# A change to a kernel

A Trainium2 kernel in raw Bass. Each change is traced through the code before it is run; then its result is given, and at the end why.

## The inputs

From the reference program:

~~~python
D_MODEL = 1024
BATCH = 1
SEQ = 256
DEPTH = 1
HEAD_DIM = 64
BLK = 128
A_GROUPS = ((128, 1), (512, 4), (2048, 16))
A_HEADS = 4
B_Q_HEADS = 8
B_KV_HEADS = 2
B_WINDOW = 128
C_HEADS = 4
N_BRANCH = 3
NUM_BUCKETS = 32
MAX_DISTANCE = max(w for w, _ in A_GROUPS)
D_FF = 4 * D_MODEL
CONV_WIDTH = 3
EPS = 1e-6
A_WIDTH = A_HEADS * HEAD_DIM
B_WIDTH = B_Q_HEADS * HEAD_DIM
C_WIDTH = C_HEADS * HEAD_DIM
B_GROUP = B_Q_HEADS // B_KV_HEADS
N_A_GROUP_HEADS = len(A_GROUPS) * A_HEADS
N_BIAS_HEADS = N_A_GROUP_HEADS + B_Q_HEADS
A_QKV_COLS = 3 * N_A_GROUP_HEADS * HEAD_DIM
B_Q_COLS = B_WIDTH
B_KV_COLS = 2 * B_KV_HEADS * HEAD_DIM
C_QKV_COLS = 3 * C_WIDTH
GATE_COLS = N_BRANCH * D_MODEL
OFF_B_Q = A_QKV_COLS
OFF_B_KV = OFF_B_Q + B_Q_COLS
OFF_C = OFF_B_KV + B_KV_COLS
OFF_GATE = OFF_C + C_QKV_COLS
IN_COLS = OFF_GATE + GATE_COLS
SCALE = HEAD_DIM ** -0.5
DEPTH_2 = 2
NA_HEADS = 8
GQA_Q_HEADS = 8
GQA_KV_HEADS = 2
GRID_W = 64
NA_WIN_ROWS = 8
NA_WIN_COLS = 16
def setup_inputs(seed=0):
    out = dict(first_inputs(seed))
    for name, value in second_inputs(seed + 1).items():
        if name != "x":
            out[name + "_2"] = value
    return out
def setup_inputs(seed=0):
    import zlib
    import numpy as np
    out = dict(_drawn_inputs(seed))
    spreads = {}
    factors = {'sinks': 4.972,
     'conv_b': 3.249,
     'norm_mix_2': 8.0,
     'gate_bias_2': 8.0,
     'qk_norm_2': 8.0,
     'na_rpb_2': 6.713,
     'swa_sink_2': 8.0,
     'norm_ffn_2': 8.0}
    for name, (base, spread) in spreads.items():
        noise = np.random.default_rng([zlib.crc32(name.encode()), seed]).standard_normal(out[name].shape)
        drawn = base * np.exp(spread * noise) if base else spread * noise
        out[name] = __import__('jax').numpy.asarray(drawn.astype(out[name].dtype))
    for name, factor in factors.items():
        out[name] = (out[name] * factor).astype(out[name].dtype)
    return out
~~~

## The kernel

This version passes the check below. Parts that the changes do not touch are left out, as marked.

~~~python
from contextlib import ExitStack, contextmanager
import numpy as np
import concourse.bass as bass
from concourse import mybir
F32 = mybir.dt.float32
F32R = mybir.dt.float32r
BF16 = mybir.dt.bfloat16
U32 = mybir.dt.uint32
ACT = mybir.ActivationFunctionType
ALU = mybir.AluOpType
AX = mybir.AxisListType
P = 128
D = 1024
S = 256
TT = S // P
KC = D // P
# ... lines 17 to 22 left out
GW = KC * GC
HW = GW // 2
HC = KC // 2
SLOTS = 3
IN_QKV, IN_GATE, BR, WO = 15, 12, 4, 4
FF_BLOCKS = 32
TOK_1 = (6, 7, 8, 14)
G_GATE = IN_QKV
G_BR = IN_QKV + IN_GATE
G_WO = G_BR + BR
G_FF = G_WO + WO
G_LAYER = G_FF + FF_BLOCKS + FF_BLOCKS // 2
L_PROJ, L_GATE, L_PQ = 9, 8, 8
LG_GATE = L_PROJ
LG_BR = LG_GATE + L_GATE
LG_WO = LG_BR + BR
# ... lines 39 to 41 left out
GROUPS = G_LAYER + LAYERS * L_GROUPS
HALVES, L_HALVES = 2 * GROUPS, 2 * L_GROUPS
F_HALF, L_HALF = 2 * G_FF, 2 * G_LAYER
# ... lines 45 to 47 left out
VAR = 4
EW = 384
NB_BUCKETS = 32
# ... lines 51 to 56 stand in the diff
RPB_PAD = 2 * GRID_W - 1
NA_KK = 6
PH = 8
# ... lines 60 to 69 left out
C_ID, C_TURN, C_BM, C_NB, C_NA, C_SW, C_COS, C_SIN, C_IOTA, C_END = np.cumsum(
    [0, P, P, S, S, GRID_W, TT * S, TT * 32, TT * 32, TOPK]).tolist()
P_G1, P_G2, P_BG, P_CV, P_SK, P_POST, P_FPOST, P_END = np.cumsum(
    [0, KC, KC, 24, FF_BLOCKS * 8, B_H, D, D]).tolist()
Q_G, Q_BG, Q_SK, Q_QKN, Q_GF, Q_KEYS, Q_END = np.cumsum(
    [0, KC, 16, NQ, QKW, D, 2 * NKEY]).tolist()
def wait_alone(eng, sem, value, passed):
    eng.wait_ge(sem, value)
    eng.sem_inc(passed, 1)
class Chain:
    def __init__(self, eng, sem):
        self.eng, self.sem, self.base, self.n = eng, sem, 0, 0
# ... lines 82 to 84 left out
    def sync(self):
        self.eng.wait_ge(self.sem, self.base + self.n)
# ... lines 87 to 89 left out
    def restart(self):
        self.sync()
        self.eng.drain()
        self.eng.sem_clear(self.sem)
# ... lines 94 to 96 left out
        before = self.base + self.n
# ... lines 98 to 104 left out
def build(nc, x_in, wstream, consts, onehot, relb, par1, par2, rpb, experts, out):
    ctx = ExitStack()
    with ctx:
        def sb(name, shape, dt=F32):
            return ctx.enter_context(nc.sbuf_tensor(name, shape, dt))
        def sem(name):
            return ctx.enter_context(nc.semaphore(name))
# ... lines 112 to 117 left out
        CONST = sb("consts", [P, C_END])
# ... lines 119 to 125 left out
        ps = ctx.enter_context(nc.psum_tensor("ps", [P, 8 * 512], F32))
# ... lines 127 to 136 left out
        ident = CONST[:, C_ID:C_ID + P]
        turn = CONST[:, C_TURN:C_TURN + P]
        before = CONST[:, C_BM:C_BM + S]
# ... lines 140 to 143 left out
        O, w0 = carve(work, w0, TT, D)
# ... lines 145 to 201 left out
        def bank(b, n=1):
            return ps[:, b * 512:(b + n) * 512]
# ... lines 204 to 207 left out
        half_done = sem("half_done")
# ... lines 209 to 212 left out
        proj_taken = sem("proj_taken")
        lproj_taken = sem("layer_proj_taken")
# ... lines 215 to 225 left out
        pT_ready, pT_taken = sem("pT_ready"), sem("pT_taken")
        lscores_ready, llogits_ready, lprobs_ready = sem("layer_scores_ready"), sem("layer_logits_ready"), sem("layer_probs_ready")
        lpT_ready, lpT_taken = sem("layer_pT_ready"), sem("layer_pT_taken")
# ... lines 229 to 253 left out
        def norm_act(act, nm, src, l, ready=None, between=None, rows=False):
# ... lines 255 to 330 left out
        def split_hi(act, n, at=0):
# ... lines 332 to 334 left out
            if n >= SLOTS:
                act.wait_ge(half_done, base + n - SLOTS + 1)
            nc.scalar.activation(WH[:, n % SLOTS, :], W[:, n % SLOTS, :], ACT.Copy).then_inc(w_hi, 1)
        def split_lo(dve, n, at=0):
# ... lines 339 to 341 left out
        def split_pe(pe, n, at=0):
            base = 0 if isinstance(at, int) else at.halves
            pe.wait_ge(w_lo, base + n + 1)
            return WH[:, n % SLOTS, :], WL[:, n % SLOTS, :]
# ... lines 346 to 348 left out
        def product(out, stat, mov, start, stop):
            nc.tensor.matmul(out, stat[0], mov[0], start=start, stop=False)
            nc.tensor.matmul(out, stat[0], mov[1], start=False, stop=False)
            return nc.tensor.matmul(out, stat[1], mov[0], start=False, stop=stop)
        def cols(pair, at, n):
            return tuple(x[:, at:at + n] for x in pair)
        def feat(c, at, n):
            return FH[:, c, at:at + n], FL[:, c, at:at + n]
        def group_fm(pe, g, b, at=0, parts=(range(KC),), also=None):
            for h in range(2):
                w = split_pe(pe, 2 * g + h, at)
                for j, chunks in enumerate(parts):
                    for c in chunks:
                        if also and h == 0:
                            also(c)
                        ins = product(ps[:, (b + j) * 512 + h * S:(b + j) * 512 + (h + 1) * S], cols(w, c * P, P), feat(c, 0, S),
                                      c == chunks[0], c == chunks[-1])
                ins.then_inc(half_done, 1)
        def group_tok(pe, g, b, at=0, also=None):
            nc.tensor.matmul(bank(b), ZERO[:, 0:P], ZERO[:, :], start=True, stop=False)
            for h in range(2):
                w = split_pe(pe, 2 * g + h, at)
                for t in range(TT):
                    for c in range(h * HC, (h + 1) * HC):
                        if also and t == 0:
                            also(c)
                        ins = product(ps[:, b * 512 + t * GC:b * 512 + (t + 1) * GC], feat(c, t * P, P), cols(w, c % HC * GC, GC),
                                      False, c == KC - 1 and t == TT - 1)
                ins.then_inc(half_done, 1)
        class Attn:
            def __init__(self, low, scores, logits, probs, pTr, pTt, batches, fills):
                self.low, self.scores, self.logits, self.probs = low, scores, logits, probs
                self.pTr, self.pTt = pTr, pTt
                self.batches, self.fills = batches, fills
        class Batch:
            def __init__(self, at, fill, rows, width, q, col, kind, bias=None, sink=None):
                self.at, self.fill, self.rows, self.width, self.q, self.col = at, fill, rows, width, q, col
                self.kind, self.bias, self.sink = kind, bias, sink
                self.n = len(rows)
                self.wide = width + (sink is not None)
# ... lines 389 to 394 stand in the diff
        def scores_pe(pe, A, b, l=0):
            if b.at:
                pe.wait_ge(A.logits, l * A.batches + b.at)
            places = []
            for r, (pieces, _) in enumerate(b.rows):
# ... lines 400 to 403 left out
            for part in (0, HD):
                for p, at, q, k in places:
                    if p == part:
                        ins = nc.tensor.matmul(ps[:, at:at + k.shape[-1]], q, k, start=True, stop=True)
                if part == 0:
                    ins.then_inc(A.low, 1)
                    pe.wait_ge(A.low, l * A.batches + b.at + 1)
            ins.then_inc(A.scores, 1)
        def transposes_pe(pe, A, fill, sources, l, fills=None):
            for f in fills or range(-(-len(sources) // 4)):
                n = fill + f
                if n >= 2:
                    pe.wait_ge(A.pTt, l * A.fills + n - 1)
                for j, src in enumerate(sources[4 * f:4 * f + 4]):
                    ins = nc.tensor.transpose(ps[:, (4 + n % 2) * 512 + j * P:(4 + n % 2) * 512 + (j + 1) * P], src, ident)
                ins.then_inc(A.pTr, 1)
        def transposed_dve(dve, A, fill, count, dst, l, fills=None):
            for f in fills or range(-(-count // 4)):
                n, m = fill + f, min(4, count - 4 * f)
                dve.wait_ge(A.pTr, l * A.fills + n + 1)
                nc.vector.tensor_copy(dst[:, 4 * f * P:(4 * f + m) * P], ps[:, (4 + n % 2) * 512:(4 + n % 2) * 512 + m * P]).then_inc(A.pTt, 1)
        def probs_pe(pe, A, b, fills, l=0):
            per = b.width // P
            pe.wait_ge(A.probs, l * A.batches + b.at + 1)
            transposes_pe(pe, A, b.fill, [b.L[:, r, k * P:(k + 1) * P] for r in range(b.n) for k in range(per)], l, fills)
# ... lines 429 to 435 stand in the diff
                                           start=k == 0, stop=k == per - 1)
            ins.then_inc(A.pTr, 1)
        def logits_dve(dve, ch, A, b, l=0):
            if b.sink is not None:
                ch.step(nc.vector.tensor_copy(b.L[:, :, b.width:], b.sink.unsqueeze(2)))
            dve.wait_ge(A.scores, l * A.batches + b.at + 1)
            src, dst, bias = b.ps, b.L[:, :, 0:b.width], b.bias
            if len(bias.shape) == 3 and bias.shape[1] != b.n:
                src = ps[:, 0:b.n * b.width].rearrange("p (n w) -> p n w", n=bias.shape[1])
                dst = LG[b.turn][:, 0:b.n * b.width].rearrange("p (n w) -> p n w", n=bias.shape[1])
            ch.link(nc.vector.scalar_tensor_tensor(out=dst, in0=src, scalar=SCALE, in1=bias,
                                                   op0=ALU.mult, op1=ALU.add))
            nc.vector.tensor_reduce(negm[b.turn][:, 0:b.n], b.L, AX.X, ALU.max, negate=True).then_inc(A.logits, 1)
        def probs_act(act, A, b, half, l=0):
            if half == 0:
                act.wait_ge(A.logits, l * A.batches + b.at + 1)
# ... lines 452 to 456 left out
        def probs_dve(dve, ch, A, b, fills, l=0):
            transposed_dve(dve, A, b.fill, b.blocks, PT.rearrange("p k n -> p (k n)"), l, fills)
# ... lines 459 to 465 stand in the diff
                ch.sync()
                nc.vector.tensor_tensor(dst.rearrange("p (n d) -> p n d", n=b.n), src.rearrange("p (n d) -> p n d", n=b.n),
                                        view(rsum[b.turn], [1, b.n], [0, HD]), ALU.mult).then_inc(A.pTt, 1)
            else:
                nc.vector.tensor_copy(dst, src).then_inc(A.pTt, 1)
        beta, keeps = LG, HN
        def stick_act(act, A, b):
            act.wait_ge(A.scores, b.at + 1)
            n = b.n * b.width
            nc.scalar.activation(beta[b.turn][:, 0:n], ps[:, 0:n], ACT.Sigmoid, scale=SCALE)
            nc.scalar.activation(keeps[:, b.turn, 0:n], ps[:, 0:n], ACT.Sigmoid, scale=-SCALE).then_inc(A.logits, 1)
        def stick_dve(dve, ch, A, b):
# ... lines 478 to 489 left out
            ch.sync()
            b3 = beta[b.turn][:, 0:n].rearrange("p (n w) -> p n w", n=b.n)
# ... lines 492 to 523 stand in the diff
                base = 0 if isinstance(at, int) else at.halves
                dve.wait_ge(half_done, base + 2 * (g0 + g) + 2)
                b = 3 * (g % 2)
                dst = two(MT, g)
                tmp = PT.rearrange("p k n -> p (k n)")[:, (g % 2) * 1024:(g % 2) * 1024 + (n_br - 1) * 512]
                for j in range(n_br):
                    ins = nc.vector.tensor_tensor(dst if j == 0 else tmp[:, (j - 1) * 512:j * 512], bank(b + j),
                                                  two(GT[:, KC * j:KC * (j + 1), :], g), ALU.mult)
# ... lines 532 to 544 left out
            for g in range(BR):
                for n in range(2 * (g0 + g), 2 * (g0 + g) + 2):
# ... lines 547 to 552 left out
        def wo_pe(pe, gates, g0, l=0, at=0):
            done = 0 if isinstance(l, int) else l * BR + BR
            for g in range(WO):
                if g >= 2:
                    pe.wait_ge(wo_taken, g - 1 if isinstance(l, int) else l * (WO - 1) + WO + g - 1)
                else:
                    pe.wait_ge(*gates)
# ... lines 560 to 565 stand in the diff
        def half(tile3, c, h, sl):
            return tile3[HD * h:HD * (h + 1), c, sl]
        def rows_a(heads, q):
# ... lines 569 to 586 left out
        for q in range(TT):
            rows = [([(half(cqT, h // 2, h % 2, slice(q * P, (q + 1) * P)),
                       half(ckT, h // 2, h % 2, slice(0, (q + 1) * P)))],
# ... lines 590 to 595 stand in the diff
            order = []
# ... lines 597 to 604 stand in the diff
        batches2 = []
        for kind in range(2):
            for q in range(TT):
                rows = []
                for h in range(NQ):
# ... lines 610 to 618 left out
                else:
                    bias = view(CONST[:, C_SW + q * S:C_SW + q * S + S], [0, NQ], [1, S])
                    sink = PAR[:, Q_SK:Q_SK + NQ]
# ... lines 622 to 632 stand in the diff
        @block.sync
        def _(sp):
            sp.dma_start(X[:, :, :], x_in.rearrange("(t p) d -> p t d", p=P)).then_inc(x_loaded, 16)
# ... lines 636 to 647 left out
            sp.dma_start(out.rearrange("(t p) d -> p t d", p=P), X[:, :, :]).then_inc(out_stored, 16)
            sp.wait_ge(out_stored, 16)
        @block.gpsimd
# ... lines 651 to 660 stand in the diff
            with pool.Fori(0, LAYERS) as l:
                with pool.Fori(0, STEPS // 2) as i:
                    for b in range(2):
# ... lines 664 to 676 left out
        def _(pe):
# ... lines 678 to 680 left out
            for v in range(VAR):
                ins = nc.tensor.matmul(bank(4 + v)[0:20, 0:EW], relb_sb[0:NB_BUCKETS + 1, :],
# ... lines 683 to 689 left out
            for what in order1:
                if what == "G":
                    if g >= 2:
                        pe.wait_ge(proj_taken, g - 1)
                    token_major = g in TOK_1
                    if g == 11:
                        b = (6 + g % 2) * 512
                        for h in range(2):
                            w = split_pe(pe, 2 * g + h)
                            for t in range(h * TT + 1 - h):
                                for c in range(KC):
                                    out = ps[:, b:b + S] if h == 0 else ps[:, b + S + t * P:b + S + (t + 1) * P]
                                    k = feat(c, 0, S) if h == 0 else feat(c, t * P, P)
                                    stat, mov = (cols(w, c * P, P), k) if h == 0 else (k, cols(w, c * P, P))
                                    ins = product(out, stat, mov, c == 0, c == KC - 1)
                            ins.then_inc(half_done, 1)
                    elif token_major:
                        group_tok(pe, g, 6 + g % 2)
                    else:
                        group_fm(pe, g, 6 + g % 2, also=(lambda c: c % 2 or pe.wait_ge(n_attn.hT, c // 2 + 1)) if g == 0 else None)
                    g += 1
                elif what == "B":
                    pe.wait_ge(bias_loaded, 64)
                    for n in range(BIAS_FILLS):
                        if n >= 4:
                            pe.wait_ge(bias_taken, n - 3)
                        nc.tensor.matmul(bank(n % 4), turn, hank[:, n * 512:(n + 1) * 512], start=True, stop=True).then_inc(bias_turned, 1)
                    pe.wait_ge(bias_taken, BIAS_FILLS)
                elif what[0] == "S":
                    b = what[1]
                    pe.wait_ge(proj_taken, 9 if b.at < 3 else 12 if b.at < 5 else 15)
# ... lines 721 to 730 stand in the diff
            for b in range(4):
                nc.tensor.matmul(bank(b), ZERO[:, 0:P], ZERO[:, :], start=True, stop=False)
            def down(n, at, last):
                for j in range(2):
                    w = split_pe(pe, n + j, at)
                    for t in range(TT):
                        for h in range(2):
                            ins = product(bank(2 * t + h), cols((FGH[:, j, :], FGL[:, j, :]), t * P, P), cols(w, h * 512, 512),
                                          False, last and j == 1)
                    ins.then_inc(half_done, 1)
            for j in range(2):
                group_fm(pe, G_FF + j, 6 + j)
            with pe.Fori(0, FF_BLOCKS // 2 - 1) as i:
                at = At(i, F_BODY)
                for j in range(2):
                    pe.wait_ge(ff_conv, i * 2 + j + 1)
                    group_fm(pe, G_FF + 2 + j, 6 + j, at)
                pe.wait_ge(ff_gated, i * 2 + 2)
                down(F_HALF + 8, at, False)
            pe.wait_ge(ff_gated, FF_BLOCKS)
            down(L_HALF - 2, 0, True)
            with pe.Fori(0, LAYERS) as l:
# ... lines 753 to 755 left out
                for what in order2:
                    if what == "G":
                        if g >= 2:
                            pe.wait_ge(lproj_taken, l * N2 + g - 1)
                        (group_tok if g < L_PROJ else group_fm)(pe, G_LAYER + g, 6 + g % 2, at, also=(
                            lambda c: c % 2 or pe.wait_ge(n_mix.hT, l * 4 + c // 2 + 1)) if g == 0 else None)
                        g += 1
                    elif what[0] == "Q":
# ... lines 764 to 766 left out
                        transposes_pe(pe, AT2, qk_fill[part], [QK[:, t, c * P:(c + 1) * P] for c in range(h0 // 2, h1 // 2) for t in range(TT)],
                                      l, what[2])
                    elif what[0] == "S":
                        part = what[1].at // TT
                        pe.wait_ge(lpT_taken, l * L_FILLS + qk_fill[part] + QK_FILLS[part])
                        scores_pe(pe, AT2, what[1], l)
# ... lines 773 to 782 stand in the diff
                    pe.wait_ge(lproj_taken, l * N2 + L_PROJ + L_GATE + h + 1)
                    if h >= 2:
                        pe.wait_ge(sc_ready, l * PH + h - 1)
                    for t in range(TT):
                        for s in range(2):
                            ins = nc.tensor.matmul(ps[:, (4 + h % 2) * 512 + (t * 2 + s) * NKEY:(4 + h % 2) * 512 + (t * 2 + s + 1) * NKEY],
# ... lines 789 to 791 left out
                for j in range(L_PQ):
                    if j >= 2:
                        pe.wait_ge(lproj_taken, l * N2 + L_PROJ + L_GATE + j - 1)
                    group_fm(pe, G_LAYER + LG_PQ + j, 6 + j % 2, at, also=(
# ... lines 796 to 799 left out
                for t in range(TT):
                    for h in range(2):
                        nc.tensor.matmul(bank(2 * t + h), ZERO[:, 0:P], ZERO[:, :], start=True, stop=False)
                    with pe.Fori(0, PH * PASSES) as i:
                        use = l * USES + i + t * PH * PASSES
                        for q in range(SETS):
                            pe.wait_ge(diag_ready, use * SETS + q + 1)
                            for r in range(q * SET, (q + 1) * SET):
                                for h in range(2):
                                    ins = nc.tensor.matmul(bank(2 * t + h), DIAG[:, r, :], ring[:, r, D + h * 512:D + (h + 1) * 512],
                                                           start=False, stop=False)
                            ins.then_inc(set_used[q], 1)
                    for h in range(2):
                        ins = nc.tensor.matmul(bank(2 * t + h), ZERO[:, 0:P], ZERO[:, :], start=False, stop=True)
                    ins.then_inc(acc_ready, 1)
        @block.scalar
        def _(act):
# ... lines 817 to 837 left out
            def take1(g):
                act.wait_ge(half_done, 2 * g + 2)
                src = bank(6 + g % 2)
                t2 = src.rearrange("p (t n) -> p t n", t=TT)
                if g < 3:
                    ins = nc.scalar.activation(aqT[:, 2 * g:2 * g + 2, :], t2, ACT.Copy)
                elif g < 6:
                    ins = nc.scalar.activation(akT[:, 2 * g - 6:2 * g - 4, :], t2, ACT.Copy)
                elif g < 9:
                    ins = nc.scalar.activation(av[:, :, (g - 6) * GC:(g - 5) * GC], t2, ACT.Copy)
                elif g < 11:
                    ins = nc.scalar.activation(bqT[:, 2 * (g - 9):2 * (g - 8), :], t2, ACT.Copy)
                elif g == 11:
                    nc.scalar.activation(bkT, src[:, 0:S], ACT.Copy)
                    ins = nc.scalar.activation(bv, src[:, S:2 * S].rearrange("p (t n) -> p t n", t=TT), ACT.Copy)
                elif g < 15:
# ... lines 854 to 858 left out
                ins.then_inc(proj_taken, 1)
            def gates_act(count, taken):
                act.wait_ge(*taken)
                gt = GT[:, 0:count, :].rearrange("p f n -> p (f n)")
                nc.scalar.activation(gt, gt, ACT.Sigmoid).then_inc(gates_on, 1)
            g, due = 0, []
            for what in order1:
                if what == "G":
                    split_hi(act, 2 * g + SLOTS)
                    if due:
                        probs_act(act, AT1, *due.pop(0))
# ... lines 870 to 872 left out
                elif what[0] == "S" and what[1].kind == "softmax":
                    due += [(what[1], 0), (what[1], 1)]
                elif what[0] == "S":
                    for b, half in due:
# ... lines 877 to 882 stand in the diff
                split_hi(act, n + SLOTS)
            root_table(300)
            act.wait_ge(wo_taken, WO)
            norm_act(act, n_post, unnormed, 0)
            norm_act(act, n_ffn, stream, 0, ready=0, rows=True)
            norm_act_hi(act, n_ffn, 0, PAR[:, P_G2:P_G2 + KC])
            def ff_init_act(j, cvw, done):
                act.wait_ge(half_done, done)
                for gv in range(2):
                    ins = nc.scalar.activation(ffacc[:, j, gv, :], bank(6 + j)[:, gv * S:(gv + 1) * S], ACT.Identity,
# ... lines 893 to 899 left out
            split_hi(act, F_HALF + 3)
            for j in range(2):
                ff_init_act(j, static_taps(j), F_HALF + 2 * j + 2)
                split_hi(act, F_HALF + 4 + j)
                ff_gelu_act(j, j)
            with act.Fori(0, FF_BLOCKS // 2 - 1) as i:
                at = At(i, F_BODY)
                split_hi(act, F_HALF + 6, at)
                for j in range(2):
                    def taps(gv, k):
                        return PAR[:, bass.ds(i * 16 + (P_CV + 16 + j * 8 + gv * 4 + k), 1)]
                    split_hi(act, F_HALF + 7 + 2 * j, at)
                    act.wait_ge(ff_prod, i * 2 + j + 1)
                    ff_init_act(j, taps, at.halves + F_HALF + 6 + 2 * j)
                    split_hi(act, F_HALF + 8 + 2 * j, at)
                    ff_gelu_act(i * 2 + 2 + j, j)
                split_hi(act, F_HALF + 11, at)
            root_table(301)
            act.wait_ge(half_done, L_HALF)
            norm_act(act, n_fpost, ff_result, 0)
            act.wait_ge(na_stored, LAYERS * 2 * NQ * 16)
            with act.Fori(0, LAYERS) as l:
# ... lines 922 to 929 left out
                norm_act_hi(act, n_mix, l, PAR[:, Q_G:Q_G + KC], first=L_HALF, at=at)
                def take2(g):
                    act.wait_ge(half_done, at.halves + L_HALF + 2 * g + 2)
                    t2 = bank(6 + g % 2).rearrange("p (t n) -> p t n", t=TT)
                    if g < 6:
                        ins = nc.scalar.activation(QK[:, :, g * GC:(g + 1) * GC], t2, ACT.Copy)
                    elif g == 6:
                        nc.scalar.activation(QK[:, :, 6 * GC:6 * GC + P], t2[:, :, 0:P], ACT.Copy)
                        ins = nc.scalar.activation(vb, t2[:, :, P:2 * P], ACT.Copy)
                    elif g < 9:
                        ins = nc.scalar.activation(va[:, :, (g - 7) * GC:(g - 6) * GC], t2, ACT.Copy)
                    else:
                        for j in range(2):
                            f = 2 * (g - L_PROJ) + j
                            ins = nc.scalar.activation(GT[:, f, :], t2[:, j, :], ACT.Identity, bias=PAR[:, Q_BG + f:Q_BG + f + 1])
                    ins.then_inc(lproj_taken, 1)
                    for part, last in enumerate((3, 6)):
                        h0, h1 = QK_PARTS[part]
                        if g == last:
                            act.wait_ge(lproj_taken, l * N2 + last + 1)
                            nc.scalar.activation(qksq[part], QK[:, :, h0 * HD:h1 * HD], ACT.Square).then_inc(qksq_ready, 1)
                        elif g == last + 1:
# ... lines 952 to 954 left out
                for what in order2:
                    if what == "G":
                        split_hi(act, L_HALF + 2 * g + SLOTS, at)
                        if due:
                            probs_act(act, AT2, *due.pop(0), l)
                        split_hi(act, L_HALF + 2 * g + 1 + SLOTS, at)
                        take2(g)
# ... lines 962 to 967 stand in the diff
                    split_hi(act, L_HALF + n + SLOTS, at)
                root_table(303)
# ... lines 970 to 975 left out
                def take_scores(h):
                    act.wait_ge(sc_done, l * PH + h + 1)
                    nc.scalar.activation(SC[:, 0:STEPS, :, :].rearrange("p (t h) s n -> p t h (s n)", h=PH)[:, :, h, :],
                                         bank(4 + h % 2).rearrange("p (t n) -> p t n", t=TT), ACT.Copy).then_inc(sc_ready, 1)
                for j in range(L_PQ):
# ... lines 981 to 983 left out
                    act.wait_ge(half_done, at.halves + L_HALF + 2 * (LG_PQ + j) + 2)
                    nc.scalar.activation(pqT[:, 2 * j:2 * j + 2, :], bank(6 + j % 2).rearrange("p (t n) -> p t n", t=TT),
                                         ACT.Copy).then_inc(lproj_taken, 1)
# ... lines 987 to 993 left out
                for t in range(TT):
                    with act.Fori(0, PH) as i:
                        for c in range(PASSES):
# ... lines 997 to 1000 left out
                            def diagonals(q):
                                act.wait_ge(w_ready, use * SETS + q + 1)
                                for r in range(q * SET, (q + 1) * SET):
                                    ins = nc.scalar.activation(DIAG[:, r, :], ident, ACT.Copy, scale=gw8[:, r:r + 1])
# ... lines 1005 to 1013 left out
        def _(dve):
            ch = Chain(dve, dve_step)
            dve.wait_ge(x_loaded, 16)
            norm_dve_pre(dve, n_attn, 0, PAR[:, P_G1:P_G1 + KC], None, first=0)
            dve.wait_ge(par1_loaded, 16)
            dve.wait_ge(const_loaded, 16)
            def take_bias():
                for n in range(BIAS_FILLS):
                    dve.wait_ge(bias_turned, n + 1)
                    nc.vector.tensor_copy(bias_all[:, n * 512:(n + 1) * 512], bank(n % 4)).then_inc(bias_taken, 1)
# ... lines 1024 to 1026 left out
            for what in order1:
# ... lines 1028 to 1031 left out
                if what == "G":
# ... lines 1033 to 1035 left out
                    if stick:
                        stick_dve(dve, ch, AT1, stick)
                        stick = None
                elif what == "B":
                    take_bias()
                elif what[0] == "T":
# ... lines 1042 to 1047 stand in the diff
                    stick = what[1]
            for n in later:
                split_lo(dve, n)
            merge_dve(dve, ch, AT1, fill_o1, G_BR, 3, (gates_on, 1))
            for g in range(WO):
                for n in range(2 * (G_WO + g) + SLOTS, 2 * (G_WO + g) + SLOTS + 2):
                    split_lo(dve, n)
                dve.wait_ge(half_done, 2 * (G_WO + g) + 2)
                nc.vector.tensor_copy(Y[:, :, g * GC:(g + 1) * GC], bank(6 + g % 2).rearrange("p (t n) -> p t n", t=TT)).then_inc(wo_taken, 1)
# ... lines 1057 to 1059 left out
            norm_dve_pre(dve, n_ffn, 0, PAR[:, P_G2:P_G2 + KC], None)
            def ff_conv_dve(blk, j, taps):
                dve.wait_ge(ff_init, blk + 1)
                for back, k in ((1, 1), (2, 0)):
                    for gv in range(2):
                        acc = ffacc[:, j, gv, back:S]
                        ins = nc.vector.scalar_tensor_tensor(out=acc, in0=bank(6 + j)[:, gv * S:(gv + 1) * S - back], scalar=taps(gv, k),
# ... lines 1067 to 1082 left out
            split_lo(dve, F_HALF + 3)
# ... lines 1084 to 1088 left out
            with ch.loop(FF_BLOCKS // 2 - 1, 4) as i:
# ... lines 1090 to 1099 left out
                dve.wait_ge(half_done, at.halves + F_HALF + 10)
                for j in range(2):
                    ff_parts_dve(i * 2 + 2 + j, j)
            dve.wait_ge(half_done, L_HALF)
# ... lines 1104 to 1106 left out
            with dve.Fori(0, LAYERS) as l:
# ... lines 1108 to 1130 left out
                def rotate(half):
                    q4 = QK[:, :, 2 * NQ * HD:].rearrange("p t (h s d) -> p t h s d", s=2, d=32)
# ... lines 1133 to 1136 left out
                    if half == 0:
                        for j, (a, c) in enumerate(((x1, cos), (x2, sin), (x1, sin), (x2, cos))):
# ... lines 1139 to 1144 left out
                for what in order2:
# ... lines 1146 to 1149 left out
                    if what == "G":
# ... lines 1151 to 1155 left out
                        elif g == 4:
                            split_lo(dve, later.pop(), at)
                            heads_normed(0).then_inc(qk_ready, 1)
                        elif g == 8:
                            ch.link(heads_normed(1))
                        elif g in (9, 10):
                            rotate(g - 9)
                        g += 1
                    elif what[0] == "S":
                        logits_dve(dve, ch, AT2, what[1], l)
                    elif what[0] == "Q":
                        h0, h1 = QK_PARTS[what[1]]
# ... lines 1168 to 1174 stand in the diff
                merge_dve(dve, ch, AT2, fill_o2, G_LAYER + LG_BR, 2, (gates_on, l + 2), l, at)
                for g in range(WO):
                    los(LG_WO + g)
                    dve.wait_ge(half_done, at.halves + L_HALF + 2 * (LG_WO + g) + 2)
                    dst = X[:, :, g * GC:(g + 1) * GC]
                    ins = nc.vector.tensor_tensor(dst, dst, bank(6 + g % 2).rearrange("p (t n) -> p t n", t=TT), ALU.add)
# ... lines 1181 to 1183 left out
                def route(k, b):
# ... lines 1185 to 1203 left out
                    def indices():
# ... lines 1205 to 1208 left out
                        both = tuple((j, eq, eq.rearrange("p (k a) -> p k a", a=TOPK)) for j, eq in enumerate((eqA, eqB)))
# ... lines 1210 to 1236 left out
                for t in range(TT):
                    with dve.Fori(0, PH // 2) as i:
                        for b in range(2):
                            k = i * 2 + (t * PH + b)
                            for c in range(PASSES):
# ... lines 1242 to 1252 left out
                                if c == 0:
# ... lines 1254 to 1256 left out
                                    parts = route(k + 1, 1 - b)
                                for q in range(SETS):
                                    dots(q)
                                    if q:
                                        weights(q - 1)
                                    if c == 0:
                                        parts[q]()
# ... lines 1264 to 1269 stand in the diff
                nc.vector.tensor_scalar(lbase, lbase, float(EXPERTS), None, ALU.add).then_inc(dve_step, 1)
                ch.n += 1
                ch.restart()
# ... lines 1273 to 1277 left out
def shape_constants():
# ... lines 1279 to 1300 left out
    for v, (step, limit) in enumerate(((1, 128), (4, 512), (16, 2048), (1, 127))):
# ... lines 1302 to 1367 left out
~~~

## The check

Each version is built for the chip and then run in the instruction-level simulator with its race detector on. The run must end, and the outputs must be finite and agree with the reference within bounds. A version can fail by a data race, a semaphore race, a deadlock, NaN or inf, wrong values, a read of memory that it has not written, or a refusal by the build. The simulator fills memory that was never written with NaN and refuses most reads of bytes that still belong to an earlier tile.

## Change 1, to the kernel above

~~~diff
--- before.py
+++ after.py
@@ -51,6 +51,7 @@
 NQ = 8
 QK_HEADS = 3 * NQ + 2
 QKW = QK_HEADS * HD
+EARLY = 2
 ROWS = 4
 GRID_W = 64
 RPB_R, RPB_C = 15, 31
@@ -389,6 +390,7 @@
                 self.blocks = self.n * width // P
                 self.copies = -(-self.blocks // 4)
                 self.fills = self.copies + 1
+                self.values = fill + self.copies
                 self.turn = at % 2
                 self.L = LG[self.turn][:, 0:self.n * self.wide].rearrange("p (n w) -> p n w", n=self.n)
                 self.ps = ps[:, 0:self.n * width].rearrange("p (n w) -> p n w", n=self.n)
@@ -429,7 +431,7 @@
         def values_pe(pe, A, b, l=0):
             per = b.width // P
             pe.wait_ge(A.pTt, l * A.fills + b.fill + b.copies)
-            out = bank(4 + (b.fill + b.copies) % 2)
+            out = bank(4 + b.values % 2)
             for r, (_, vals) in enumerate(b.rows):
                 for k, v in enumerate(vals):
                     ins = nc.tensor.matmul(out[:, r * HD:(r + 1) * HD], PT[:, r * per + k, :], v,
@@ -459,7 +461,7 @@
             if b.kind == "softmax" and fills[0] == 0:
                 ch.step(nc.vector.reciprocal(rsum[b.turn][:, 0:b.n], sums[b.turn][:, 0:b.n]))
         def heads_dve(dve, ch, A, b, l=0):
-            n = b.fill + b.copies
+            n = b.values
             dve.wait_ge(A.pTr, l * A.fills + n + 1)
             dst, src = O[:, b.q, b.col:b.col + b.n * HD], bank(4 + n % 2)[:, 0:b.n * HD]
             if b.kind == "softmax":
@@ -492,32 +494,59 @@
             ch.link(nc.vector.tensor_tensor(b3, b3, prod[:, :, 1:], ALU.mult))
             mask = before[:, S - w:S]
             nc.vector.tensor_tensor(b3, b3, view(mask, [0, b.n], [1, w]), ALU.mult).then_inc(A.probs, 1)
-        def heads_parts(eng, A, fill, l):
-            for f in range(4):
+        def heads_first(batches):
+            batches[-2].values += EARLY
+            batches[-1].fill += EARLY
+            batches[-1].values += EARLY
+        def heads_parts(eng, A, fill, l, fills):
+            for f in fills:
                 n = fill + f
-                src = bank(4 + n % 2)
+                src = bank(6 + f if f < EARLY else 4 + n % 2)
                 if eng is nc.scalar:
                     eng.wait_ge(A.pTr, l * A.fills + n + 1)
                     nc.scalar.activation(two(FH, f), src, ACT.Copy).then_inc(heads_hi, 1)
                 else:
                     eng.wait_ge(heads_hi, l * 4 + (0 if isinstance(l, int) else 4) + f + 1)
                     nc.vector.tensor_tensor(two(FL, f), src, two(FH, f), ALU.subtract).then_inc(A.pTt, 1)
+        def turn_heads(pe, A, fill, l, fills):
+            tiles = [O[:, t, c * P:(c + 1) * P] for c in range(KC) for t in range(TT)]
+            if fills[0] >= EARLY:
+                transposes_pe(pe, A, fill, tiles, l, fills)
+                return
+            for f in fills:
+                for j, src in enumerate(tiles[4 * f:4 * f + 4]):
+                    ins = nc.tensor.transpose(ps[:, (6 + f) * 512 + j * P:(6 + f) * 512 + (j + 1) * P], src, ident)
+                ins.then_inc(A.pTr, 1)
+        def early_heads_pe(pe, A, b, taken, l=0):
+            pe.wait_ge(*taken)
+            pe.wait_ge(A.pTt, l * A.fills + b.fill)
+            turn_heads(pe, A, b.fill + b.copies, l, range(EARLY))
+        def early_branch_pe(pe, A, b, g0, chunks, l=0, at=0):
+            pe.wait_ge(A.pTt, l * A.fills + b.fill + b.copies + EARLY)
+            for h in range(2):
+                w = split_pe(pe, 2 * g0 + h, at)
+                for c in chunks:
+                    product(ps[:, h * S:(h + 1) * S], cols(w, c * P, P), feat(c, 0, S), c == chunks[0], c == chunks[-1])
         def branches_pe(pe, A, fill, g0, parts, l=0, at=0):
-            transposes_pe(pe, A, fill, [O[:, t, c * P:(c + 1) * P] for c in range(KC) for t in range(TT)], l)
+            pe.wait_ge(A.pTt, l * A.fills + fill + EARLY)
+            turn_heads(pe, A, fill, l, range(EARLY, 4))
             pe.wait_ge(A.pTt, l * A.fills + fill + 4)
             for g in range(BR):
                 if g >= 2:
                     pe.wait_ge(br_taken, g - 1 if isinstance(l, int) else l * BR + BR + g - 1)
-                group_fm(pe, g0 + g, 3 * (g % 2), at, parts=parts)
+                if g == 0:
+                    group_fm(pe, g0, 1, at, parts=parts[1:])
+                else:
+                    group_fm(pe, g0 + g, 3 * (g % 2), at, parts=parts)
         def merge_act(act, A, fill, g0, l=0, at=0):
-            heads_parts(nc.scalar, A, fill, l)
+            heads_parts(nc.scalar, A, fill, l, range(EARLY, 4))
             for n in range(2 * g0, 2 * (g0 + BR)):
                 split_hi(act, n + SLOTS, at)
             for g in range(BR):
                 act.wait_ge(merged, g + 1 if isinstance(l, int) else l * BR + BR + g + 1)
                 nc.scalar.activation(two(FH, g), two(MT, g), ACT.Copy).then_inc(mt_hi, 1)
         def merge_dve(dve, ch, A, fill, g0, n_br, gates, l=0, at=0):
-            heads_parts(nc.vector, A, fill, l)
+            heads_parts(nc.vector, A, fill, l, range(EARLY, 4))
             dve.wait_ge(*gates)
             done = 0 if isinstance(l, int) else l * BR + BR
             def merge(g):
@@ -560,6 +589,8 @@
                 group_tok(pe, g0 + g, 6 + g % 2, at,
                           also=(lambda c: c % 2 or pe.wait_ge(mt_lo, done + c // 2 + 1)) if g == 0 else None)
         AT1 = Attn(low_scores, scores_ready, logits_ready, probs_ready, pT_ready, pT_taken, 7, 0)
+        PARTS1 = range(0, 2), range(2, 6), range(6, 8)
+        PARTS2 = range(0, 4), range(4, 8)
         batches1 = []
         def add1(**kw):
             batches1.append(Batch(len(batches1), sum(b.fills for b in batches1), **kw))
@@ -590,6 +621,7 @@
                      [cv[:, k, h * HD:(h + 1) * HD] for k in range(q + 1)]) for h in range(C_H)]
             add1(rows=rows, width=(q + 1) * P, q=q, col=(A_H + B_H) * HD, kind="stick")
         fill_o1 = sum(b.fills for b in batches1)
+        heads_first(batches1)
         def turned(b):
             return ["G", ("T", b, range(0, min(2, b.copies)))] + (["G", ("T", b, range(2, b.copies))] if b.copies > 2 else ["G"])
         def attention(batches):
@@ -597,8 +629,11 @@
             for b in batches[1:]:
                 order += [("S", b)] + ([("V", batches[b.at - 2])] if b.at > 1 else []) + turned(batches[b.at - 1])
             return order
+        def last_steps(batches):
+            b, last = batches[-2:]
+            return [("O", b), ("V", b), ("T", last, range(last.copies)), ("P", b), ("V", last)]
         order1 = ["G"] * 9 + ["B", "G", ("S", batches1[0]), "G", "G"] + attention(batches1)
-        order1 += ["G"] * (IN_QKV + IN_GATE - order1.count("G")) + [("V", batches1[-2]), ("T", batches1[-1], range(batches1[-1].copies)), ("V", batches1[-1])]
+        order1 += ["G"] * (IN_QKV + IN_GATE - order1.count("G")) + last_steps(batches1)
         assert order1.count("G") == IN_QKV + IN_GATE
         QK_FILLS = (4, 3)
         qk_fill = (0, QK_FILLS[0])
@@ -622,11 +657,12 @@
                 batches2.append(Batch(len(batches2), sum(QK_FILLS) + sum(b.fills for b in batches2), rows=rows, width=S, q=q,
                                       col=kind * NQ * HD, kind="softmax", bias=bias, sink=sink))
         fill_o2 = sum(QK_FILLS) + sum(b.fills for b in batches2)
+        heads_first(batches2)
         L_FILLS = fill_o2 + 4
         AT2 = Attn(llow_scores, lscores_ready, llogits_ready, lprobs_ready, lpT_ready, lpT_taken, 4, L_FILLS)
         order2 = ["G"] * (L_PROJ - 2) + [("Q", 0, range(0, 2)), "G", ("Q", 0, range(2, 4)), "G",
                                          ("S", batches2[0]), "G", "G", ("Q", 1, range(0, 2)), ("Q", 1, range(2, 3))]
-        order2 += attention(batches2) + [("V", batches2[-2]), ("T", batches2[-1], range(batches2[-1].copies)), ("V", batches2[-1])]
+        order2 += attention(batches2) + last_steps(batches2)
         assert order2.count("G") == L_PROJ + L_GATE
         N2 = L_PROJ + L_GATE + L_PQ
         block = ctx.enter_context(nc.Block())
@@ -651,10 +687,10 @@
         def _(pool):
             nc.gpsimd.memset(ZERO[:, :], 0.0)
             nc.gpsimd.memset(lbase, 0.0).then_inc(zeroed, 1)
-            pool.wait_ge(half_done, 4 * IN_QKV)
             for l in range(LAYERS):
                 for r in range(2):
                     for h in range(NQ):
+                        pool.wait_ge(half_done, F_HALF + 2 + (l * 2 + r) * NQ + h)
                         at = ((l * NQ + h) * RPB_R + 5 - r) * GRID_W * RPB_PAD + GRID_W - 1
                         pool.dma_start(na_rows[l, r * GRID_W:(r + 1) * GRID_W, h, :].rearrange("p (k n) -> p k n", k=NA_KK),
                                        bass.AP(tensor=rpb.tensor, offset=at, ap=[[RPB_PAD - 1, GRID_W], [GRID_W * RPB_PAD, NA_KK], [1, GRID_W]])).then_inc(na_stored, 16)
@@ -721,10 +757,13 @@
                     scores_pe(pe, AT1, b)
                 elif what[0] == "T":
                     probs_pe(pe, AT1, what[1], what[2])
+                elif what[0] == "O":
+                    early_heads_pe(pe, AT1, what[1], (proj_taken, IN_QKV + IN_GATE))
+                elif what[0] == "P":
+                    early_branch_pe(pe, AT1, what[1], G_BR, PARTS1[0])
                 else:
                     values_pe(pe, AT1, what[1])
-            pe.wait_ge(pT_taken, fill_o1)
-            branches_pe(pe, AT1, fill_o1, G_BR, (range(0, 2), range(2, 6), range(6, 8)))
+            branches_pe(pe, AT1, fill_o1, G_BR, PARTS1)
             wo_pe(pe, (proj_taken, IN_QKV + IN_GATE), G_WO)
             norm_pe(pe, n_ffn, 0)
             pe.wait_ge(n_ffn.hT, 4)
@@ -773,10 +812,13 @@
                     elif what[0] == "T":
                         pe.wait_ge(lproj_taken, l * N2 + L_PROJ)
                         probs_pe(pe, AT2, what[1], what[2], l)
+                    elif what[0] == "O":
+                        early_heads_pe(pe, AT2, what[1], (lproj_taken, l * N2 + L_PROJ + L_GATE), l)
+                    elif what[0] == "P":
+                        early_branch_pe(pe, AT2, what[1], G_LAYER + LG_BR, PARTS2[0], l, at)
                     else:
                         values_pe(pe, AT2, what[1], l)
-                pe.wait_ge(lpT_taken, l * L_FILLS + fill_o2)
-                branches_pe(pe, AT2, fill_o2, G_LAYER + LG_BR, (range(0, 4), range(4, 8)), l, at)
+                branches_pe(pe, AT2, fill_o2, G_LAYER + LG_BR, PARTS2, l, at)
                 wo_pe(pe, (lproj_taken, l * N2 + L_PROJ + L_GATE), G_LAYER + LG_WO, l, at)
                 norm_pe(pe, n_peer, l)
                 def key_scores(h):
@@ -877,6 +919,8 @@
                         probs_act(act, AT1, b, half)
                     due = []
                     stick_act(act, AT1, what[1])
+                elif what[0] == "O":
+                    heads_parts(nc.scalar, AT1, what[1].fill + what[1].copies, 0, range(EARLY))
             gates_act(3 * KC, (proj_taken, IN_QKV + IN_GATE))
             merge_act(act, AT1, fill_o1, G_BR)
             for n in range(2 * G_WO, 2 * (G_WO + WO)):
@@ -962,6 +1006,8 @@
                         g += 1
                     elif what[0] == "S":
                         due += [(what[1], 0), (what[1], 1)]
+                    elif what[0] == "O":
+                        heads_parts(nc.scalar, AT2, what[1].fill + what[1].copies, l, range(EARLY))
                 gates_act(2 * KC, (lproj_taken, l * N2 + L_PROJ + L_GATE))
                 merge_act(act, AT2, fill_o2, G_LAYER + LG_BR, l, at)
                 for n in range(2 * LG_WO, 2 * LG_PQ):
@@ -1042,6 +1088,10 @@
                     probs_dve(dve, ch, AT1, what[1], what[2])
                 elif what[0] == "V":
                     heads_dve(dve, ch, AT1, what[1])
+                elif what[0] == "O":
+                    heads_parts(nc.vector, AT1, what[1].fill + what[1].copies, 0, range(EARLY))
+                elif what[0] == "P":
+                    pass
                 elif what[1].kind == "softmax":
                     logits_dve(dve, ch, AT1, what[1])
                 else:
@@ -1168,7 +1218,9 @@
                         transposed_dve(dve, AT2, qk_fill[what[1]], h1 - h0, qkT[:, h0 // 2:h1 // 2, :].rearrange("p c n -> p (c n)"), l, what[2])
                     elif what[0] == "T":
                         probs_dve(dve, ch, AT2, what[1], what[2], l)
-                    else:
+                    elif what[0] == "O":
+                        heads_parts(nc.vector, AT2, what[1].fill + what[1].copies, l, range(EARLY))
+                    elif what[0] == "V":
                         heads_dve(dve, ch, AT2, what[1], l)
                 for n in later:
                     split_lo(dve, n, at)
@@ -1264,6 +1316,7 @@
                                         if q == SETS - 1:
                                             parts[SETS]()
                                 weights(SETS - 1)
+                for t in range(TT):
                     dve.wait_ge(acc_ready, l * TT + t + 1)
                     nc.vector.tensor_tensor(X[:, t, :], X[:, t, :], ps[:, 2 * t * 512:(2 * t + 2) * 512], ALU.add).then_inc(x_ready, 1)
                 ch.sync()
~~~

### Trace

1. The hunks, in order.
 - `EARLY = 2` and `self.values = fill + self.copies` are new.
 - `values_pe` and `heads_dve` take the bank and fill index from `b.values`.
 - `heads_first` shifts fill numbers of the last two batches. `heads_parts` takes `fills` and uses banks 6 and 7 for f<2.
 - `turn_heads`, `early_heads_pe` and `early_branch_pe` are new. They touch O, FH, FL, banks 6, 7 and 0, and `pTr`/`pTt`.
 - `branches_pe`, `merge_act` and `merge_dve` do only heads 2 and 3; group 0 runs `parts[1:]` into bank 1 onward.
 - `PARTS1`, `PARTS2` and `last_steps` are new; both orders end in O, V, T, P, V.
 - Pool: one `half_done` wait per bias-row DMA replaces a single earlier wait.
 - PE, ACT and DVE loops get O and P arms.
 - DVE: the `acc_ready` wait and X add move out of the t loop into their own.

2. Fill numbers, stage one. The last two batches are stick with 4 heads. q=0: width 128, 4 blocks, copies 1, fills 2. q=1: width 256, 8 blocks, copies 2, fills 3. Let the first start at F, so `fill_o1` = F+5, computed before `heads_first`. Afterwards: T of b is F; early heads `b.fill + b.copies + f` are F+1, F+2; `values` of b is F+3; last fills F+4, F+5; its values F+6; late heads `fill_o1 + 2, 3` are F+7, F+8. PE issues exactly O, V, T, V, late heads, one `pTr` increment each. DVE takes them in the same order. No gap, no repeat; total still `fill_o1 + 4`.

3. Layer numbers. Eight heads of width 256 give 16 blocks, copies 4, fills 5. b: F..F+3; early heads F+4, F+5; values F+6; last F+7..F+10; values F+11; late heads `fill_o2`(F+10)+2, +3 = F+12, F+13. `L_FILLS` = F+14, so the next l begins right. `heads_hi` thresholds `l*4+4+f+1` are met in f order 0..3 since ACT runs O before `merge_act`.

4. Are banks 4 and 5 reused safely, with numbers skipped? Stage one: V of b uses the bank of parity F+3, last used by F-1; its wait `b.fill + b.copies` = F+1 covers that. T last at F+4 waits `n - 1` = F+3, previous user F, taken. F+5 waits F+4, the take of V's F+3. Values F+6 waits `pTt` ≥ F+6, covering F+4. Late head F+7 waits F+7. In the layer, V at F+6 waits F+4 and its bank's previous user F+2 was taken at F+3; T at F+8 waits F+7, the take of F+6. Each writer follows the reader.

5. Banks 6 and 7 for the early heads. The previous readers are `take1`/`take2`. `pe.wait_ge(*taken)` asks for proj_taken 27, or `l * N2 + 17`, the last projection's copy. The following writer is `wo_pe`, whose g<2 wait is only the gates value. However, `branches_pe` first has `pe.wait_ge(A.pTt, l * A.fills + fill + EARLY)`, which includes both early subtracts, and a subtract follows the ACT copy through `heads_hi`. No collision remains on those two banks.

6. Is O complete for c 0..3 when transposed? Those are columns 0..511. In stage one they hold A and half of B, written by batches 0..4; in the layer, kind 0, batches 0 and 1. The wait `pTt >= b.fill` = F. The final `heads_dve` before b has index F-1 and raises the count to F. V for that batch precedes O in the list, since `attention` emits `("V", batches[b.at - 2])`. The bytes are written and signalled.

7. FH and FL are overwritten early. Could a projection still read them? PE matmuls complete in program order (as the Trainium skill's PSUM page states), and the O transposes follow every G; ACT waits on their `pTr`. DVE follows ACT. Projections already read FH beside stick work in the old order, so those buffers cannot be the stick scratch. Safe.

8. `early_branch_pe` writes bank 0. Its older readers are score readers. T of last precedes it and waits `A.probs` of last, which follows the reading of its scores. It reads FH/FL chunks 0,1 or 0..3; its wait `b.fill + b.copies + EARLY`, with P carrying b and not last, is F+3 (layer F+6): exactly both subtracts. Start and stop close h=0 before h=1's start clears the bank's bits; the data stay, which the Trainium skill's PSUM page states, and nothing accumulates onto bank 0 later.

9. Weight halves: P needs 54 and 55 both split, with no `half_done` raised between. `split_hi` of 55 needs half_done ≥ 53, satisfied. ACT's G for g=26 splits 2g+3 = 55 and 2g+4 = 56 before O. In the second G arm DVE uses `split_lo(dve, later.pop(), at)`, which suits one deferred half, 2g+4, with 2g+3 done at once. If 55 stayed in `later` until after the loop, DVE would stop in V of last, PE in P: a cycle. The DVE lines 1028-1035 and 1146-1155 that fill and flush `later` are left out; the printed pop leans to 56 only, which P does not need.

10. Group 0 later: `group_fm(pe, g0, 1, parts=parts[1:])` re-waits the same `w_lo` values and raises `half_done` once per half, so slots stay held and the count is unchanged. Merge reads banks 0, 1, 2 (layer 0, 1) after that. Group 1 in banks 3..5 follows `pTt >= fill + 4`.

11. Cycle check. PE O waits on takes ACT made earlier; ACT O waits on PE O; DVE O on ACT; PE T last on DVE O (F+3) and V. Gates on ACT come after O and nothing in O..V needs them. In the layer, `due` is empty by O: each S adds two halves and two G's follow. No cycle on printed lines.

12. Pool: thresholds run from F_HALF+2 to F_HALF+2+16·LAYERS-1, F_HALF+33 for two layers, below L_HALF = F_HALF+96. Only PE raises `half_done`. ACT waits `na_stored` in full after L_HALF. The data is therefore complete, and nothing printed waits sooner.

13. X add. After both t, DVE waits `l*TT+1`, then `+2`; PE shows no wait on X between t, and its banks 0,1 and 2,3 are disjoint. The t=1 prefetch stays in the Fori. `x_ready` still gains two before `ch.sync()`.

14. Weighing. Renumbering, banks and buffers close on printed waits. The riskiest new access is the early bank-0 product, closed by the P wait at F+3 and the T wait on probs. The residue is a possible hang if the unseen `later` handling holds half 55. The forecast is a pass.

Verdict before the run: it passes the check (chance of passing: 83 in 100).

### Result

The version passed the check.

## Why change 1 passed

A near version deadlocked:

~~~text
DeadlockException: Deadlock detected!
simulate(): machine quiescent with 42 timeline(s) still parked — deadlock:
  core 0 I-166: parked on SemWait { wait: SyncWait { sync_type: semaphore, id: 107, ant_name: Some("half_done"), wait_mode: sem_ge_imm, wait_value: Some(167), wait_reg: None }, receive_overhead_ns: 8 }
  core 0 I-2805: parked on SemWait { wait: SyncWait { sync_type: semaphore, id: 218, ant_name: Some("n_mix_normed"), wait_mode: sem_ge_reg, wait_value: None, wait_reg: Some("PE_tmp_2802") }, receive_overhead_ns: 29 }
~~~

From that version to this one:

~~~diff
--- before.py
+++ after.py
@@ -691,5 +691,5 @@
                 for r in range(2):
                     for h in range(NQ):
-                        pool.wait_ge(half_done, F_HALF + 4 + 3 * ((l * 2 + r) * NQ + h))
+                        pool.wait_ge(half_done, F_HALF + 2 + (l * 2 + r) * NQ + h)
                         at = ((l * NQ + h) * RPB_R + 5 - r) * GRID_W * RPB_PAD + GRID_W - 1
                         pool.dma_start(na_rows[l, r * GRID_W:(r + 1) * GRID_W, h, :].rearrange("p (k n) -> p k n", k=NA_KK),
~~~

The easiest place to break is Pool's new wait before each bias-row DMA. ACT holds every layer back with `act.wait_ge(na_stored, LAYERS * 2 * NQ * 16)`, so no threshold may need a half product that belongs to the layers. By the code, `F_HALF` is 70 and `L_HALF` is 166. The message's last threshold fits two layers, which is 32 DMAs.

In this version `F_HALF + 2 + (l * 2 + r) * NQ + h` runs from 72 to 103. PE raises `half_done` to 166 by `down(L_HALF - 2, 0, True)` without needing `na_stored`, so all 32 DMAs can be issued.

The near version's `F_HALF + 4 + 3 * (...)` ends at 74 + 93 = 167, which the message names. That last DMA needs the first layer half. That half needs the layer's norm, ACT reaches the norm only after the full `na_stored`, and that count includes the DMA. The second printed wait, on `n_mix_normed` through register `PE_tmp_2802`, is likely PE in the first layer; its own line is left out.

The early bank-0 product is also ordered. Its FH and FL chunks are covered by `pe.wait_ge(A.pTt, l * A.fills + b.fill + b.copies + EARLY)`, and the last scores by the probs wait in `probs_pe`. The rule that decides the near failure, a wait that depends on its own completion, comes from the code and the message. Chip behaviour: not run.

The trace in hindsight. The forecast was right. Step 12 decided it: its top, F_HALF+33 = 103, lies below F_HALF+96 = 166, and it saw ACT's full `na_stored` wait. It did not spell out the cycle that a threshold above 166 would close.

Two false steps. Step 1 says the PE, ACT and DVE loops get O and P arms; the diff adds no P arm to ACT or to DVE's layer loop, and neither needs one. Step 8, "nothing accumulates onto bank 0 later": group 2 writes bank 0 again (3 * (2 % 2) = 0) and `down` accumulates there, each after a fresh `start=True`, so its closing stands.

Step 9 rested on the left-out handling of `later`; the pass shows that no hang arose there in the simulator. Step 6's batch-to-column map for stage one and step 7's claim about stick scratch also rest on left-out lines or inference.

To carry over. When one early wait is split into a rising threshold per DMA, compute the last threshold and check that the counter can reach it before the point where another engine waits for all those DMAs.
